# A change to a kernel

A Trainium2 kernel in raw Bass. Each change is traced through the code before it is run; then its result is given, and at the end why.

## The inputs

From the reference program:

~~~python
D_MODEL = 1024
BATCH = 1
SEQ = 256
DEPTH = 1
PLE_DIM = 256
HEAD_DIM = 64
D_MIX = D_MODEL
SB_HEADS = D_MIX // 2 // HEAD_DIM
RET_HEADS = D_MIX // 2 // HEAD_DIM
SB_WIDTH = SB_HEADS * HEAD_DIM
RET_WIDTH = RET_HEADS * HEAD_DIM
D_IN = 3 * SB_WIDTH + 4 * RET_WIDTH
Q_BLOCK = 128
RET_CHUNK = 128
ROPE_BASE = 10000.0
N_EXPERTS = 32
TOP_K = 4
D_EXPERT = D_MODEL
SWIGLU_LIMIT = 7.0
SWIGLU_ALPHA = 1.702
MOE_BLOCK = 128
EPS = 1e-6
DEPTH_2 = 2
CHUNK = 64
N_MIXERS = 2
N_LAYERS_A = (DEPTH_2 + 1) // 2
N_LAYERS_B = DEPTH_2 // 2
SGU_BLOCK = 128
SGU_WIDTH = 2 * D_MODEL
SGU_GROUPS = 16
SGU_GROUP_DIM = SGU_WIDTH // SGU_GROUPS
RWKV_HEAD_DIM = 64
RWKV_HEADS = D_MODEL // RWKV_HEAD_DIM
DECAY_LORA = 64
AAA_LORA = 64
MV_LORA = 32
GATE_LORA = 128
FFN_HIDDEN = 4 * D_MODEL
RMS_EPS = 1e-6
LN_EPS = 1e-5
GN_EPS = 64e-5
_drawn_inputs = setup_inputs
def setup_inputs(seed=0):
    out = dict(first_inputs(seed))
    for name, value in second_inputs(seed + 1).items():
        if name != "x":
            out[name + "_2"] = value
    return out
def setup_inputs(seed=0):
    import zlib
    import numpy as np
    out = dict(_drawn_inputs(seed))
    spreads = {}
    factors = {'sb_q_gain': 3.634,
     'sb_k_gain': 2.885,
     'b_up_gate': 5.627,
     'b_down': 6.476,
     'g_ple_norm': 8.0,
     'sgu_b_in_2': 6.988,
     'sgu_ln_g_2': 5.258,
     'sgu_ln_b_2': 8.0,
     'rwkv_w_lora_a_2': 8.0,
     'rwkv_w_lora_b_2': 8.0,
     'rwkv_a0_2': 7.311,
     'rwkv_k_k_2': 29.043,
     'rwkv_k_a_2': 5.419,
     'rwkv_ln_g_2': 6.317,
     'rwkv_ln_b_2': 28.106}
    for name, (base, spread) in spreads.items():
        noise = np.random.default_rng([zlib.crc32(name.encode()), seed]).standard_normal(out[name].shape)
        drawn = base * np.exp(spread * noise) if base else spread * noise
        out[name] = __import__('jax').numpy.asarray(drawn.astype(out[name].dtype))
    for name, factor in factors.items():
        out[name] = (out[name] * factor).astype(out[name].dtype)
    return out
~~~

## The kernel

This version passes the check below. Parts that the changes do not touch are left out, as marked.

~~~python
from contextlib import ExitStack
import numpy as np
import concourse.bass as bass
from concourse import mybir
F32 = mybir.dt.float32
F32R = mybir.dt.float32r
BF16 = mybir.dt.bfloat16
I32 = mybir.dt.int32
U32 = mybir.dt.uint32
ALU = mybir.AluOpType
ACT = mybir.ActivationFunctionType
AX = mybir.AxisListType
P = 128
T = 256
TC = T // P
D = 1024
KC = D // P
# ... lines 18 to 25 left out
CAP = 64
# ... lines 27 to 31 left out
RING = FRONT + 3
# ... lines 33 to 59 left out
        self.sem, self.n = sem, 0
# ... lines 61 to 64 left out
class Core:
    def __init__(self, nc, dram, out, ctx):
# ... lines 67 to 75 left out
        self.xT = ctx.enter_context(nc.sbuf_tensor("xT", [P, KC, T], F32))
# ... lines 77 to 79 left out
        self.stat = ctx.enter_context(nc.sbuf_tensor("stat", [P, 8], F32))
        self.banks = ctx.enter_context(nc.psum_tensor("banks", [P, 8, BANK], F32))
        self.dve_chain = Chain(ctx.enter_context(nc.semaphore("dve_chain")))
        self.act_chain = Chain(ctx.enter_context(nc.semaphore("act_chain")))
        self.root = ctx.enter_context(nc.sbuf_tensor("root", [P, 2, RH], F32))
    def dve_rstd(self, dve, ins, var, work=None):
        v, chain, n = self.nc.vector, self.dve_chain, var.shape[1]
# ... lines 87 to 96 left out
        def sb(name, shape, dt=F32):
            return es.enter_context(self.nc.sbuf_tensor(name, shape, dt))
        def sem(name):
            self.expert_semaphores.append(self.nc.alloc_semaphore(name))
            return self.expert_semaphores[-1]
# ... lines 102 to 106 left out
        self.number = sb("number", [P, BLOCKS * 2 * CAP])
# ... lines 108 to 117 left out
    def load_up(self, sp, e, q, slot=None, landed=None):
        sp.dma_start(slot or self.slot(UP_SLOT[q]), self.dram["w_up"][bass.ds(e * P, P), q * SLOT:(q + 1) * SLOT]).then_inc(
            landed or self.up_in[q], 16)
    def load_down(self, sp, e, h, slot=None, landed=None):
# ... lines 122 to 145 left out
    def col(self, name, c=0, n=1):
        at = COLS[name][0] + c
        return self.cols[:, at:at + n]
# ... lines 149 to 153 left out
class Norm:
    def __init__(self, core, es, tag, gain, xn, first_bank=0):
# ... lines 156 to 158 left out
        self.by_act = core.semaphore(f"{tag}_by_act")
        self.by_dve = core.semaphore(f"{tag}_by_dve")
    def dve_scales(self, dve, second_squared):
        c, v, chain = self.core, self.core.nc.vector, self.core.dve_chain
# ... lines 163 to 182 left out
    def act_take(self, act):
        c = self.core
        for b in (0, 2):
            act.wait_ge(self.turned, b + 1)
            for k in (2 * b, 2 * b + 1):
                c.nc.scalar.activation(c.xT[:, k, :], self._bank(b)[:, (k % 2) * T:(k % 2 + 1) * T], ACT.Copy,
                                       scale=c.col(self.gain, k)).then_inc(self.by_act, 1)
# ... lines 190 to 196 left out
    def act_high(self, act, high):
        c = self.core
        for k in range(KC):
            act.wait_ge(self.turned, k // 2 + 1)
            c.nc.scalar.activation(high[:, k, :], self._bank(k // 2)[:, (k % 2) * T:(k % 2 + 1) * T], ACT.Copy,
                                   scale=c.col(self.gain, k)).then_inc(self.by_act, 1)
# ... lines 203 to 214 left out
class Turn:
    def __init__(self, core, tag, gain, first_bank):
        self.core, self.gain, self.b0 = core, gain, first_bank
        self.turned = core.semaphore(f"{tag}_turned")
        self.high_done = core.semaphore(f"{tag}_high")
# ... lines 220 to 231 left out
    def act_high(self, act, high, k):
        c = self.core
        act.wait_ge(self.turned, k // 2 + 1)
        c.nc.scalar.activation(high[:, k, :], self._half_bank(k), ACT.Copy,
                               scale=c.col(self.gain, k)).then_inc(self.high_done, 1)
# ... lines 237 to 249 left out
def keep_busy(c, bank, n):
    for i in range(n):
        c.nc.tensor.matmul(c.banks[:, bank, 0:P], c.ident[:, :], c.ident[:, :], start=True, stop=True)
# ... lines 253 to 255 left out
        ins = nc.tensor.matmul(out, lhs[i], rhs[i], start=start and i == 0, stop=stop and i == n - 1)
    return ins
def mixer_stage(c):
# ... lines 259 to 271 left out
    with ExitStack() as es:
        def sb(name, shape, dt=F32):
            return es.enter_context(nc.sbuf_tensor(f"m_{name}", shape, dt))
        def sem(name):
            return c.semaphore(f"m_{name}")
# ... lines 277 to 280 left out
        squares = sb("squares", [P, TC, HW])
# ... lines 282 to 309 left out
        rstd, eps_sq = c.stat[:, 0:TC], c.stat[:, TC:2 * TC]
# ... lines 311 to 341 left out
        with nc.Block() as block:
# ... lines 343 to 385 left out
            def _(pe):
# ... lines 387 to 405 left out
                def scores(bank, keys, queries, p, stop):
                    for cols, rows in ((slice(0, T), slice(0, P)), (slice(T, DIAG), slice(P, T))):
                        for h in (2 * p, 2 * p + 1):
                            ins = nc.tensor.matmul(c.banks[:, bank + h % 2, cols], keys[half(h), p, rows],
                                                   queries[half(h), p, rows.start:T], start=cols.start == 0, stop=stop,
                                                   skip_group_check=True)
                    return ins
                def first(p):
# ... lines 414 to 416 left out
                def second(p):
# ... lines 418 to 421 left out
                    for h in (2 * p, 2 * p + 1):
                        out, s = c.banks[:, Z_B + h % 2, :], soft[:, h, :]
                        nc.tensor.matmul(out[:, P:T], allneg[:, :], s[:, T:DIAG], start=False, stop=False,
                                         skip_group_check=True)
                    for h in (2 * p, 2 * p + 1):
                        out, s = c.banks[:, Z_B + h % 2, :], soft[:, h, :]
                        ins = nc.tensor.matmul(out[:, 0:DIAG], sufsum[:, :], s[:, 0:DIAG], start=False, stop=True,
                                               skip_group_check=True)
                    ins.then_inc(arg_done, 1)
                def values(p):
# ... lines 432 to 439 left out
                    for h in heads:
                        nc.tensor.matmul(out[h][:, P:T], v[h][:, 1, :], w[h][:, T:DIAG], start=True, stop=False,
                                         skip_group_check=True)
                    for h in heads:
                        ins = nc.tensor.matmul(out[h][:, 0:T], v[h][:, 0, :], w[h][:, 0:T], start=False, stop=True,
                                               skip_group_check=True)
# ... lines 446 to 596 left out
            def _(act):
# ... lines 598 to 630 left out
                def take_y(p):
                    act.wait_ge(y_done, p + 1)
                    nc.scalar.activation(yT[:, p, :], c.banks[:, Y_B + p % 2, 0:T], ACT.Copy).then_inc(y_taken, 1)
                def take_values(at, which):
                    act.wait_ge(w_used, (at + 1) * KC)
                    act.wait_ge(rstd_ready, 1)
                    for tc in range(TC):
                        nc.scalar.activation(val[:, which, tc, :], c.banks[:, proj(at, tc), :], ACT.Copy,
                                             scale=rstd[:, tc:tc + 1]).then_inc(v_taken, 1)
# ... lines 640 to 644 left out
                for k in range(KC):
                    act.wait_ge(turned, k // 2 + 1)
                    nc.scalar.activation(x_part[0][:, k, :], c.banks[:, TURN_B + k // 2, (k % 2) * T:(k % 2 + 1) * T],
                                         ACT.Copy, scale=c.col("g_mix", k)).then_inc(x_high, 1)
# ... lines 649 to 698 left out
                for tc in range(TC):
                    nc.scalar.activation(gate[:, tc, :], c.banks[:, proj(6, tc), :], ACT.Silu,
                                         scale=rstd[:, tc:tc + 1]).then_inc(opened, 1)
                act.wait_ge(r_done, PAIRS)
                act.wait_ge(squares_read, 4)
                nc.scalar.activation(squares[:, :, :], c.banks[:, R_B:R_B + TC, :], ACT.Square).then_inc(r_squared, 1)
                for tc in range(TC):
                    act.wait_ge(yb_turned, tc + 1)
                    nc.scalar.activation(yT[:, PAIRS:2 * PAIRS, tc * P:(tc + 1) * P],
                                         c.banks[:, TURN_B + tc, :].rearrange("p (a t) -> p a t", a=PAIRS),
                                         ACT.Copy).then_inc(yb_taken, 1)
            @block.vector
            def _(dve):
# ... lines 712 to 732 left out
                def take_turned(first, g, done, scales):
                    a = g // 2
                    dve.wait_ge(done, g + 1)
                    vec.tensor_scalar(qkT[:, first + a, g % 2 * 2:g % 2 * 2 + 2, :].rearrange("p a b -> p (a b)"),
                                      c.banks[:, TURN_B + g, :], scales[a], None, ALU.mult).then_inc(took_dve, 1)
                def soften(p):
# ... lines 739 to 741 left out
                    vec.scalar_tensor_tensor(soft[:, s, :], positive[:, s, :], 2.0, z, ALU.mult, ALU.subtract).then_inc(
# ... lines 743 to 793 left out
                for k in range(KC):
                    dve.wait_ge(x_high, k // 2 * 2 + 2)
                    vec.scalar_tensor_tensor(x_part[1][:, k, :], c.banks[:, TURN_B + k // 2, (k % 2) * T:(k % 2 + 1) * T],
                                             c.col("g_mix", k), x_part[0][:, k, :], ALU.mult,
                                             ALU.subtract).then_inc(x_low, 1)
# ... lines 799 to 812 left out
                vec.tensor_copy(gain_col[:, 1:2], c.col("sb_k")).then_inc(rstd_ready, 1)
# ... lines 814 to 870 left out
def expert_stage(c):
# ... lines 872 to 874 left out
    with c.experts, ExitStack() as es:
        def sb(name, shape, dt=F32):
            return es.enter_context(nc.sbuf_tensor(name, shape, dt))
        def sem(name):
            return c.semaphore(name)
        c.stage_semaphores += c.expert_semaphores
        y, number, work_list = c.y, c.number, c.work_list
# ... lines 882 to 888 stand in the diff
        logits = sb("logits", [P, TC, E])
        top = sb("top", [P, TC, 8])
# ... lines 891 to 898 left out
        rank = sb("rank", [P, TC, E])
        spreadT = sb("spreadT", [2 * CAP, T])
# ... lines 901 to 903 left out
        bias = sb("bias", [3 * E, 2 * D])
        chooser = sb("chooser", [3 * E, E])
        bias_part = sb("bias_part", [3 * E, 2 * D], BF16)
# ... lines 907 to 917 stand in the diff
        def by_k(x, tc):
            return x[:, tc, :].rearrange("t (k p) -> t k p", k=KC)
        root_done, first_part, rest_done, second_part, third_part = (sem(n) for n in (
            "x_root_done", "first_part", "rest_done", "second_part", "third_part"))
        turned, by_act, squared = (sem(n) for n in ("x_turned", "x_by_act", "x_squared"))
        router_gained = sem("router_gained")
        routed, negated, exped, marked, ones_done, cleared = (sem(n) for n in (
            "routed", "negated", "exped", "marked", "ones_done", "cleared"))
# ... lines 926 to 929 left out
            "bias_in", "bias_split", "bias_rest", "chooser_in"))
        picked, spread_ready, spread_turned, spreadT_ready = (sem(n) for n in (
# ... lines 932 to 937 stand in the diff
            "down_used", "e_y_ready", "chosen_ready", "summed"))
        def listed_at(eng, at, top_value):
# ... lines 940 to 943 left out
        def times(i, m, a):
            if isinstance(i, tuple):
                n, one = i
                return n * (3 * m) + (one * m + a)
            return i * m + a
        with nc.Block() as block:
            @block.sync
            def _(sp):
                def load(e, n, at):
                    if n < UPS:
                        c.load_up(sp, e, n, slots[at], landed[at])
                    else:
                        c.load_down(sp, e, n - UPS, slots[at], landed[at])
                def item(n, one):
                    for s in range(FRONT):
                        if not isinstance(n, int) or one > 1 or s > 2:
                            ago, last = divmod(s - RING, FRONT)
                            if last < UPS:
                                sp.wait_ge(up_used, n * (3 * UPS) + ((one + ago) * UPS + last + 1))
# ... lines 963 to 969 stand in the diff
                        if s < UPS:
# ... lines 971 to 973 left out
                        load(e, s, (FRONT + s) % RING)
# ... lines 975 to 988 left out
            def _(pool):
                pool.wait_ge(c.router_in, 32)
                nc.gpsimd.tensor_tensor(c.w_router[:, :, :], c.w_router[:, :, :],
                                        c.col("g_ffn", 0, KC).unsqueeze(2).to_broadcast([P, KC, E]),
# ... lines 993 to 996 left out
                for lo in (E, CAP + E):
                    nc.gpsimd.memset(y[lo:lo + E, :], 0.0)
                    pool.drain()
                    nc.gpsimd.memset(spreadT[lo:lo + E, :], 0.0)
# ... lines 1001 to 1014 stand in the diff
                                                       start=a == 0 and tc == 0 and k == 0, stop=a == 2 and tc == TC - 1,
                                                       skip_group_check=True)
                    ins.then_inc(gathered, 1)
                def combine(stop):
                    for tc in range(TC):
                        for h in range(2):
                            half = slice(CAP * h, CAP * (h + 1))
                            ins = nc.tensor.matmul(c.banks[:, SUM + 2 * tc + h, :],
# ... lines 1023 to 1039 left out
                def open_sums():
# ... lines 1041 to 1043 left out
                    for i in range(2 * TC):
                        nc.tensor.matmul(c.banks[:, SUM + i, :], nothing[:, 0:P], nothing[:, :], start=True, stop=False)
                    pe.wait_ge(c.b_down_in, 32)
                def weights(i, n):
                    one = i[1] if isinstance(i, tuple) else 0 if isinstance(i, int) else 1
                    lap, at = divmod(FRONT * one + n, RING)
# ... lines 1050 to 1052 left out
                        pe.wait_ge(landed[at], 16)
                    else:
# ... lines 1055 to 1064 stand in the diff
                            turn_gates()
                        if k % 2 == 0:
                            up = weights(i, k // 2)
                        for bank, h, at in quarters:
                            o = (k % 2) * 2 * D + at
                            ins = nc.tensor.matmul(c.banks[CAP * h:CAP * (h + 1), bank, :], xsT[:, k, :],
# ... lines 1071 to 1073 left out
                    pe.wait_ge(chosen_ready, times(i, 1, 1))
                    pe.wait_ge(bias_split, 3)
                    for bank, h, at in quarters:
                        ins = nc.tensor.matmul(c.banks[CAP * h:CAP * (h + 1), bank, :], choose[:, :],
                                               bias_part[:, at:at + BANK], start=False, stop=True)
                    ins.then_inc(up_used, 1)
                    if first:
                        open_sums()
                    pe.wait_ge(y_ready, times(i, 1, 1))
                    pe.wait_ge(spreadT_ready, times(i, 1, 1))
                    combine(False)
                    pe.wait_ge(spread_ready, times(i, 1, 1))
                    for tc in range(TC):
                        ins = nc.tensor.transpose(c.banks[:, DOWN, tc * P:(tc + 1) * P], spread[:, tc, :],
# ... lines 1088 to 1094 stand in the diff
                        ins = nc.tensor.transpose(c.banks[:, TURN, j * P:(j + 1) * P],
                                                  act_h[:, j:BANK:KC // 2], c.ident[:, :])
                    ins.then_inc(h_turned, 1)
                    pe.wait_ge(hT_ready, times(i, 1, 2))
                    pe.wait_ge(spreadT_ready, times(i, 1, 2))
                    for k in range(KC):
                        j, half = k % (KC // 2), k // (KC // 2)
                        at = j * P + half * CAP
                        if j == 0:
                            down = weights(i, UPS + half)
                        for h in range(2):
                            o = j * D + h * BANK
# ... lines 1107 to 1118 left out
                for k in range(KC):
                    pe.wait_ge(by_act, k // 2 + 1)
                    for tc in range(TC):
                        ins = nc.tensor.matmul(c.banks[:, LOGIT, tc * E:(tc + 1) * E], c.xT[:, k, tc * P:(tc + 1) * P],
                                               c.w_router[:, k, :], start=k == 0 and tc == 0, stop=k == KC - 1,
                                               skip_group_check=True)
# ... lines 1125 to 1130 stand in the diff
                    if tc:
                        nc.tensor.matmul(out, ones[:, :], chosen[:, 0, 0, :], start=True, stop=False)
                    ins = nc.tensor.matmul(out, c.upto[:, :], chosen[:, tc, 0, :], start=not tc, stop=True)
                ins.then_inc(ranked, 1)
                for tc in range(TC):
# ... lines 1136 to 1142 stand in the diff
                item(0, True)
                with pe.Fori(0, (E - 2) // 3) as n:
# ... lines 1145 to 1156 left out
            def _(act):
                def item(i):
                    act.wait_ge(glu_ready, i + 1)
                    nc.scalar.activation(sig[:, :], glu[:, :], ACT.Sigmoid, scale=ALPHA).then_inc(sig_ready, 1)
                    act.wait_ge(spread_turned, i + 1)
                    nc.scalar.activation(spreadT[:, :], c.banks[:, DOWN, 0:T], ACT.Copy).then_inc(spreadT_ready, 1)
                    act.wait_ge(h_turned, i + 1)
                    nc.scalar.activation(hT[:, :], c.banks[:, TURN, :], ACT.Copy).then_inc(hT_ready, 1)
                    act.wait_ge(down_used, i * DOWNS + DOWNS)
# ... lines 1166 to 1172 stand in the diff
                    nc.scalar.activation(c.xT[:, 2 * b:2 * b + 2, :].rearrange("p k t -> p (k t)"),
                                         c.banks[:, TURN_X + b, :], ACT.Copy).then_inc(by_act, 1)
                act.wait_ge(root_done, 1)
# ... lines 1176 to 1184 stand in the diff
                                         accum_out=gate_sum[:, tc:tc + 1]).then_inc(exped, 1)
                act.wait_ge(bias_in, 48)
                for i in range(3):
                    if i:
# ... lines 1189 to 1194 stand in the diff
                with act.Fori(1, items) as i:
                    item(i)
# ... lines 1197 to 1210 stand in the diff
                    v.tensor_tensor(bias[at, :], bias[at, :], bias_part[at, :], ALU.subtract).then_inc(bias_rest, 1)
                def summed_hits(pair):
                    chain(dve, v.tensor_tensor(pair[:, :, 0:2, :], pair[:, :, 0:2, :], pair[:, :, 2:4, :], ALU.add))
                def pick_item(e, b):
                    for tc in range(TC):
# ... lines 1216 to 1221 stand in the diff
                                    ALU.mult).then_inc(xs_ready, 1)
                def choose_item(e):
                    v.tensor_copy(choose[:, :], chooser[:, bass.ds(e, 1)].to_broadcast([3 * E, CAP])).then_inc(
                        chosen_ready, 1)
                def item(i, e, b, after, first):
                    if not first:
                        dve.wait_ge(spread_turned, i)
                    for tc in range(TC):
                        ins = v.tensor_scalar(spread[:, tc, :], number[:, bass.ds(b * (2 * CAP), 2 * CAP)],
                                              rank[:, tc, bass.ds(e, 1)], gates[:, tc, bass.ds(e, 1)],
                                              ALU.is_equal, ALU.mult)
                    ins.then_inc(spread_ready, 1)
                    dve.wait_ge(gathered, i + 1)
                    pick_item(*after)
                    dve.wait_ge(up_used, i * UPS + UPS)
                    v.tensor_scalar(glu[:, :], c.banks[:, GLU, :], LIMIT, None, ALU.min).then_inc(glu_ready, 1)
                    v.tensor_scalar(lin[:, :], c.banks[:, LIN, :], LIMIT, -LIMIT, ALU.min, ALU.max).then_inc(
# ... lines 1239 to 1244 left out
                    v.tensor_tensor(act_h[:, :], lin[:, :], sig[:, :], ALU.mult).then_inc(h_ready, 1)
                    choose_item(after[0])
# ... lines 1247 to 1253 stand in the diff
                v.nop().then_inc(root_done, 1)
                dve.wait_ge(c.router_in, 32)
                dve.wait_ge(c.r_const_in, 64)
                dve.wait_ge(routed, 1)
                for tc in range(TC):
                    ins = v.scalar_tensor_tensor(logits[:, tc, :], c.banks[:, LOGIT, tc * E:(tc + 1) * E],
                                                 rstd[:, tc:tc + 1], c.b_router[:, :], ALU.mult, ALU.add)
# ... lines 1261 to 1268 left out
                chain(dve, v.tensor_tensor(hit[:, 0, :, :, :], c.expert_no[:, :].unsqueeze(1).unsqueeze(1).to_broadcast(
                    [P, TC, TOPK, E]), top_f[:, :, 0:TOPK].unsqueeze(3).to_broadcast([P, TC, TOPK, E]), ALU.is_equal))
                v.tensor_tensor(hit[:, 1, :, 0:2, :], hit[:, 0, :, 0:2, :], hit[:, 0, :, 2:4, :], ALU.add)
                chain(dve, v.tensor_scalar(neg_max[:, :], top[:, :, 0], -1.0, None, ALU.mult))
                chain(dve, v.tensor_tensor(chosen[:, :, :, :], hit[:, 1, :, 0:1, :].to_broadcast([P, TC, BLOCKS - 1, E]),
# ... lines 1274 to 1300 stand in the diff
                                           gate_sum[:, :].unsqueeze(2).to_broadcast([P, TC, TOPK]), ALU.mult))
                chain(dve, v.tensor_tensor(hit[:, 1, :, :, :], hit[:, 0, :, :, :],
                                           gate[:, :, :].unsqueeze(3).to_broadcast([P, TC, TOPK, E]), ALU.mult))
                summed_hits(hit[:, 1, :, :, :])
                v.tensor_tensor(gates[:, :, :], hit[:, 1, :, 0, :], hit[:, 1, :, 1, :], ALU.add).then_inc(gates_ready, 1)
                rest_of_bias(1)
# ... lines 1307 to 1315 left out
                dve.wait_ge(gates_turned, 1)
                for lo in (0, CAP):
                    ins = v.tensor_copy(spreadT[lo:lo + E, :], c.banks[lo:lo + E, GATES, 0:T])
                ins.then_inc(gates_taken, 1)
                dve.wait_ge(gates_ready, 1)
                item(0, 0, 0, (1, 0), True)
                items = count(dve)
                with dve.Fori(1, items) as i:
                    item(i, listed_at(dve, i + EXPERT_AT, E - 1), listed_at(dve, i + BLOCK_AT, BLOCKS - 1),
                         (listed_at(dve, i + (EXPERT_AT + 1), E - 1), listed_at(dve, i + (BLOCK_AT + 1), BLOCKS - 1)),
                         False)
                for tc in range(TC):
                    for h in range(2):
                        dve.wait_ge(summed, 2 * tc + h + 1)
                        s = c.x[:, tc, h * BANK:(h + 1) * BANK]
                        v.tensor_tensor(s, s, c.banks[:, SUM + 2 * tc + h, :], ALU.add)
def embedding_stage(c):
# ... lines 1333 to 1337 left out
    with ExitStack() as es:
        def sb(name, shape, dt=F32):
            return es.enter_context(nc.sbuf_tensor(f"p_{name}", shape, dt))
        def sem(name):
            return c.semaphore(f"p_{name}")
# ... lines 1343 to 1351 left out
        rstd, rstd_ready = c.stat[:, 0:TC], sem("rstd_ready")
# ... lines 1353 to 1355 left out
        def low(eng, vec, k):
            eng.wait_ge(w_high, k + 1)
            vec.tensor_tensor(w_part[1][:, k, :], w_raw[:, k, :], w_part[0][:, k, :], ALU.subtract).then_inc(
                w_low[k % 2], 1)
        with nc.Block() as block:
# ... lines 1361 to 1389 left out
            def _(act):
                def high(k):
                    act.wait_ge(gate_in[k // 2], 16)
                    nc.scalar.activation(w_part[0][:, k, :], w_raw[:, k, :], ACT.Copy).then_inc(w_high, 1)
# ... lines 1394 to 1400 left out
                for i in range(2 * TC):
# ... lines 1402 to 1404 left out
                    nc.scalar.activation(opened[:, i % 2, :], c.banks[:, 4 + i, :], ACT.Sigmoid,
                                         scale=rstd[:, i // 2:i // 2 + 1]).then_inc(sig_done, 1)
# ... lines 1407 to 1423 left out
def gating_stage(c):
# ... lines 1425 to 1431 left out
    with ExitStack() as es:
        def sem(name):
            return c.semaphore(name)
        def sb(name, shape, dt=F32):
            return es.enter_context(nc.sbuf_tensor(name, shape, dt))
# ... lines 1437 to 1461 left out
        rstd = c.stat[:, 0:TC]
# ... lines 1463 to 1480 left out
        with nc.Block() as block:
# ... lines 1482 to 1576 left out
            def _(act):
# ... lines 1578 to 1612 left out
                for tc in range(TC):
                    act.wait_ge(v_centred, 1)
                    act.wait_ge(v_square, tc)
                    nc.scalar.activation(centred, v_t[:, tc, :], ACT.Square, bias=mom[:, 0, tc:tc + 1],
                                         accum_out=mom[:, 1, tc:tc + 1]).then_inc(v_square, 1)
# ... lines 1618 to 1662 left out
            def _(dve):
# ... lines 1664 to 1683 left out
                for tc in range(TC):
                    v.tensor_scalar(c.diag[:, tc, :], c.ident[:, :], rstd[:, tc:tc + 1], None, ALU.mult).then_inc(
# ... lines 1686 to 1723 left out
                def low_out(f):
                    dve.wait_ge(w_high, OUT0 + f + 1)
                    v.tensor_tensor(out_place(1, f), out_raw(f), out_place(0, f), ALU.subtract).then_inc(
                        w_low[0], 1)
                def gated(b):
                    dve.wait_ge(s_done, b + 1)
                    bank = c.banks[:, b, :].rearrange("p (g c i) -> p g c i", g=2, c=TC)
# ... lines 1731 to 1735 left out
                def low_y(b):
                    dve.wait_ge(y_high, b + 1)
                    at = slice(2 * b, 2 * b + 2)
                    v.tensor_tensor(y_part[1][:, at, :], uT[:, at, :], y_part[0][:, at, :], ALU.subtract).then_inc(
# ... lines 1740 to 1764 left out
class EmbeddingWeights:
    def __init__(self, core):
        nc, d = core.nc, core.dram
        self.semaphores = []
        def sem(name):
            self.semaphores.append(nc.alloc_semaphore(f"p_{name}"))
            return self.semaphores[-1]
        with ExitStack() as es:
            es.enter_context(nc.sbuf_tensor("p_below_weights", [P, SLOT], F32))
# ... lines 1774 to 1789 left out
class GatingWeights:
    def __init__(self, core):
        nc = core.nc
        self.semaphores = []
        def sem(name):
            self.semaphores.append(nc.alloc_semaphore(f"g_{name}"))
            return self.semaphores[-1]
        with ExitStack() as es:
            es.enter_context(nc.sbuf_tensor("g_below_ring", [P, 4 * 4096], F32))
# ... lines 1799 to 1809 left out
class FeedForwardWeights:
    def __init__(self, core, layer, offset):
        nc, d = core.nc, core.dram
        self.semaphores = []
        def sem(name):
            self.semaphores.append(nc.alloc_semaphore(f"f{layer}_{name}"))
            return self.semaphores[-1]
        with ExitStack() as es:
            if offset:
                es.enter_context(nc.sbuf_tensor(f"f{layer}_below_ring", [P, offset], F32))
# ... lines 1820 to 1836 left out
def ffn_stage(c, layer):
# ... lines 1838 to 1842 left out
    with ExitStack() as es:
        def sb(name, shape, dt=F32):
            return es.enter_context(nc.sbuf_tensor(f"f{layer}_{name}", shape, dt))
        def sem(name):
            return c.semaphore(f"f{layer}_{name}")
# ... lines 1848 to 1880 left out
        with nc.Block() as block:
# ... lines 1882 to 1890 left out
            def _(pe):
# ... lines 1892 to 1896 left out
                def body(i, s, last):
# ... lines 1898 to 1908 left out
                    def down(j):
                        pe.wait_ge(h_low, chunks + (j + 1 + FC))
                        pe.wait_ge(w2_low, chunks + (j + 1))
                        for tc in range(TC):
                            for o in range(2):
                                for n, (h, w) in enumerate(((h_hi, w2_hi), (h_hi, w2_lo), (h_lo, w2_hi))):
                                    ins = nc.tensor.matmul(
                                        c.banks[:, OUT + 2 * tc + o, :], h[:, j, tc * P:(tc + 1) * P],
                                        w[:, j, o * BANK:(o + 1) * BANK], start=False,
                                        stop=last and j == FC - 1 and n == 2)
                                if last and j == FC - 1:
                                    ins.then_inc(out_done, 1)
                        if not (last and j == FC - 1):
# ... lines 1922 to 1931 stand in the diff
            @block.scalar
            def _(act):
                def high1(s, count, j):
# ... lines 1935 to 1938 left out
                    nc.scalar.activation(w1_hi[:, j, :, :], w1_raw[s][:, :, j * P:(j + 1) * P],
                                         ACT.Copy).then_inc(w1_high, 1)
                def high2(s, count, j):
                    act.wait_ge(w2_in[s], count)
                    nc.scalar.activation(w2_hi[:, j, :], w2_raw[s][:, j, :], ACT.Copy).then_inc(w2_high, 1)
# ... lines 1944 to 1952 left out
                def body(i, s, last):
                    chunks = i * (2 * FC) + s * FC
                    nxt, count1, count2 = 1 - s, i * 16 + 16, i * 16 + (16 + 16 * s)
                    def work(j):
# ... lines 1957 to 1961 left out
                        nc.scalar.activation(h_hi[:, j, :], relu[:, j, :], ACT.Square).then_inc(h_high, 1)
# ... lines 1963 to 1972 left out
            def _(dve):
                vec = nc.vector
                def low1(s, count, j):
                    dve.wait_ge(w1_high, count)
                    vec.tensor_tensor(w1_lo[:, j, :, :], w1_raw[s][:, :, j * P:(j + 1) * P], w1_hi[:, j, :, :],
                                      ALU.subtract).then_inc(w1_low, 1)
                def low2(s, count, j):
                    dve.wait_ge(w2_high, count)
                    vec.tensor_tensor(w2_lo[:, j, :], w2_raw[s][:, j, :], w2_hi[:, j, :],
                                      ALU.subtract).then_inc(w2_low, 1)
# ... lines 1983 to 1991 left out
                def body(i, s, last):
# ... lines 1993 to 1997 left out
                    def work(j):
# ... lines 1999 to 2002 left out
                        vec.tensor_tensor(h_lo[:, j, :], square[:, j, :], h_hi[:, j, :], ALU.subtract).then_inc(
# ... lines 2004 to 2021 left out
def rwkv_stage(c):
# ... lines 2023 to 2032 left out
    with ExitStack() as es:
        def sb(name, shape, dt=F32):
            return es.enter_context(nc.sbuf_tensor(f"w_{name}", shape, dt))
        def sem(name):
            return c.semaphore(f"w_{name}")
# ... lines 2038 to 2164 left out
        with nc.Block() as block:
# ... lines 2166 to 2260 left out
            def _(pe):
# ... lines 2262 to 2481 left out
                def y_from_state(*chunks):
                    for h in range(RH):
                        for n in chunks:
                            tc, j = divmod(n, J)
                            ins = nc.tensor.matmul(
# ... lines 2487 to 2489 left out
                                skip_group_check=True)
# ... lines 2491 to 2909 left out
        "number": np.tile(np.tile(np.arange(1, T + 1).reshape(BLOCKS, 1, CAP), (1, 2, 1)).reshape(1, -1), (P, 1)).astype(f32),
# ... lines 2911 to 2918 left out
    def col(v):
        return v.reshape(-1, P).T
# ... lines 2921 to 2929 left out
    rows = {"ret_q": a["ret_q_gain"], "ret_k": a["ret_k_gain"],
            "gn_g": a["ret_gn_gain"], "gn_b": a["ret_gn_bias"], "b_router": a["b_router"], "inv_freq": inv_freq,
            "b_v": a["sgu_b_in_2"][0, SGU:], "ln_g": a["sgu_ln_g_2"], "ln_b": a["sgu_ln_b_2"],
            "b_s": a["sgu_b_s_2"], "final": a["final_norm_g_2"], "rln_g": a["rwkv_ln_g_2"],
            "rln_b": a["rwkv_ln_b_2"]}
# ... lines 2935 to 2962 left out
~~~

## The check

Each version is built for the chip and then run in the instruction-level simulator with its race detector on. The run must end, and the outputs must be finite and agree with the reference within bounds. A version can fail by a data race, a semaphore race, a deadlock, NaN or inf, wrong values, a read of memory that it has not written, or a refusal by the build. The simulator fills memory that was never written with NaN and refuses most reads of bytes that still belong to an earlier tile. The race detector takes semaphore waits and drains, with what follows from them, as order. Queue order serves between TensorE's matmuls and transposes, except in the row-tile case below; on another engine it does not order a compute instruction's write after an earlier compute instruction's read, whatever the distance. It also counts as data races, when nothing orders them, two engines on one PSUM bank and 32-partition quadrant, reads included; two matmuls from different row tiles of one tiling mode into one bank and quadrant; and two Pool instructions in which different Q7 cores both read or both write the same 16 partitions, the cores being counted from each operand's start partition. A wait on an engine's compute instruction covers its earlier compute instructions. Most reads of SBUF or PSUM bytes last written under another tensor's name are refused, padding included.

## Change 1, to the kernel above

~~~diff
--- before.py
+++ after.py
@@ -882,7 +882,8 @@
         more = sb("more_slots", [P, (RING - FRONT) * SLOT])
         slots = [c.slot(i) for i in UP_SLOT + DOWN_SLOT] + [more[:, i * SLOT:(i + 1) * SLOT] for i in range(RING - FRONT)]
         landed = c.up_in + c.down_in + [sem(f"slot_in{i}") for i in range(FRONT, RING)]
-        rest = slots[RING - 1][:, 0:TC * D].rearrange("p (c n) -> p c n", c=TC)
+        squares = slots[RING - 1][:, 0:TC * D].rearrange("p (c n) -> p c n", c=TC)
+        rest = c.xT[:, :, :].rearrange("p k t -> p (k t)").rearrange("p (c n) -> p c n", c=TC)
         parts = sb("parts", [P, 3, TC, D], BF16)
         ones = sb("ones", [P, P])
         nothing = sb("nothing", [1, BANK], BF16)
@@ -907,11 +908,12 @@
         choose = sb("choose", [3 * E, CAP], BF16)
         xsT = sb("xsT", [P, KC, CAP])
         pick = sb("pick", [P, TC, CAP], BF16)
+        first_pick = sb("first_pick", [P, TC, CAP])
         spread = sb("spread", [P, TC, 2 * CAP])
         glu, sig, lin, act_h = (c.xT[:, 2 * i:2 * i + 2, :].rearrange("p k t -> p (k t)") for i in range(4))
         hT = sb("hT", [P, BANK])
         rstd = c.stat[:, 0:TC]
-        GLU, LIN, DOWN, TURN, SUM = 0, 1, 2, 3, 4
+        GLU, LIN, DOWN, TURN, SUM, IDLE = 0, 1, 2, 3, 4, 5
         TURN_X, LOGIT, RANK, EXTRA, GATES = 4, 0, 1, 6, 7
         def rows(x, tc):
             return x[:, tc, :].rearrange("t (p k) -> t k p", k=KC)
@@ -932,6 +934,7 @@
             "picked", "spread_ready", "spread_turned", "spreadT_ready"))
         gathered, xs_ready, up_used, halves_read = (sem(n) for n in (
             "gathered", "xs_ready", "up_used", "halves_read"))
+        half_gathered, half_ready = sem("half_gathered"), sem("half_ready")
         glu_ready, sig_ready, h_ready, h_turned, hT_ready = (sem(n) for n in (
             "glu_ready", "sig_ready", "h_ready", "h_turned", "hT_ready"))
         down_used, y_ready, chosen_ready, summed = (sem(n) for n in (
@@ -963,7 +966,7 @@
                             else:
                                 sp.wait_ge(down_used, n * (3 * DOWNS) + ((one + ago) * DOWNS + last + 1 - UPS))
                         elif s == 2:
-                            sp.wait_ge(third_part, TC)
+                            sp.wait_ge(root_done, 1)
                         load(n * 3 + one, s, (FRONT * one + s) % RING)
                 def late_item(i, e):
                     for s in range(FRONT):
@@ -1001,14 +1004,33 @@
                     pool.drain()
                 nc.gpsimd.memset(nothing[:, :], 0.0).then_inc(cleared, 1)
                 pool.drain()
+                pool.wait_ge(routed, 1)
+                for tc in range(TC):
+                    pool.wait_ge(first_part, tc + 1)
+                    nc.gpsimd.scalar_tensor_tensor(by_k(rest, tc), rows(c.x, tc), rstd[:, tc:tc + 1],
+                                                   by_k(parts[:, 0, :, :], tc), ALU.mult,
+                                                   ALU.subtract).then_inc(rest_done, 1)
+                for tc in range(TC):
+                    pool.wait_ge(second_part, tc + 1)
+                    nc.gpsimd.tensor_tensor(parts[:, 2, tc, :], rest[:, tc, :], parts[:, 1, tc, :],
+                                            ALU.subtract).then_inc(third_part, 1)
             @block.tensor
             def _(pe):
+                def first_gather():
+                    pe.wait_ge(picked, 1)
+                    for bank, ks, done in ((TURN, range(KC // 2), half_gathered), (DOWN, range(KC // 2, KC), gathered)):
+                        for k in ks:
+                            for tc in range(TC):
+                                ins = nc.tensor.matmul(c.banks[:, bank, k * CAP:(k + 1) * CAP], rows(c.x, tc)[:, k, :],
+                                                       first_pick[:, tc, :], start=tc == 0 and k == ks[0],
+                                                       stop=tc == TC - 1, skip_group_check=True)
+                        ins.then_inc(done, 1)
                 def gather(n, first=False):
                     pe.wait_ge(picked, n + 1)
+                    if first:
+                        pe.wait_ge(third_part, TC)
                     for a in range(3):
                         for tc in range(TC):
-                            if first:
-                                pe.wait_ge((first_part, second_part, third_part)[a], tc + 1)
                             for k in range(KC):
                                 ins = nc.tensor.matmul(c.banks[:, TURN, k * CAP:(k + 1) * CAP],
                                                        parts[:, a, tc, k * P:(k + 1) * P], pick[:, tc, :],
@@ -1055,10 +1077,15 @@
                         pe.wait_ge(landed[at], i * 16 + 16 * (lap + 1 + 2 * ((E - 2) // 3) - (E - 1)))
                     return slots[at]
                 def item(i, first):
-                    pe.wait_ge(xs_ready, times(i, 1, 1))
+                    if first:
+                        pe.wait_ge(half_ready, 1)
+                    else:
+                        pe.wait_ge(xs_ready, times(i, 1, 1))
                     pe.wait_ge(halves_read, times(i, 1, 1))
                     quarters = [(bank, h, bank * D + h * BANK) for bank in (GLU, LIN) for h in range(2)]
                     for k in range(KC):
+                        if first and k == KC // 2:
+                            pe.wait_ge(xs_ready, 1)
                         if first and k == 3:
                             finish_list()
                         if first and k == 5:
@@ -1088,7 +1115,7 @@
                                                   c.ident[:, :])
                     ins.then_inc(spread_turned, 1)
                     pe.wait_ge(hT_ready, times(i, 1, 1))
-                    gather(times(i, 1, 1))
+                    gather(times(i, 1, 1), first)
                     pe.wait_ge(h_ready, times(i, 1, 1))
                     pe.wait_ge(xs_ready, times(i, 1, 2))
                     for j in range(KC // 2):
@@ -1125,6 +1152,7 @@
                 ins.then_inc(routed, 1)
                 pe.wait_ge(c.r_const_in, 64)
                 pe.wait_ge(ones_done, 1)
+                keep_busy(c, IDLE, 12)
                 pe.wait_ge(marked, 1)
                 for tc in range(TC):
                     out = c.banks[:, RANK, tc * E:(tc + 1) * E]
@@ -1136,7 +1164,7 @@
                     ins = nc.tensor.matmul(c.banks[0:E3, EXTRA, 0:1], chosen[:, tc, :, :].rearrange("p b e -> p (b e)"),
                                            ones[:, 0:1], start=tc == 0, stop=tc == 1)
                 ins.then_inc(ranked, 1)
-                gather(0, True)
+                first_gather()
                 pe.wait_ge(flagged, 1)
                 nc.tensor.matmul(c.banks[0:E3, EXTRA, 1:2], c.upto[0:E3, 0:E3], flag[:, :], start=True,
                                  stop=True).then_inc(placed, 1)
@@ -1166,7 +1194,7 @@
                     nc.scalar.activation(y[:, :], c.banks[:, DOWN, :], ACT.Copy).then_inc(y_ready, 1)
                 for s in (spreadT_ready, hT_ready, y_ready):
                     act.nop().then_inc(s, 1)
-                nc.scalar.activation(rest[:, 1, :], c.x[:, 1, :], ACT.Square, accum_out=c.stat[:, 1:2]).then_inc(
+                nc.scalar.activation(squares[:, 1, :], c.x[:, 1, :], ACT.Square, accum_out=c.stat[:, 1:2]).then_inc(
                     squared, 1)
                 for b in range(KC // 2):
                     act.wait_ge(turned, b + 1)
@@ -1176,9 +1204,6 @@
                 for tc in range(TC):
                     nc.scalar.activation(by_k(parts[:, 0, :, :], tc), rows(c.x, tc), ACT.Copy,
                                          scale=rstd[:, tc:tc + 1]).then_inc(first_part, 1)
-                for tc in range(TC):
-                    act.wait_ge(rest_done, tc + 1)
-                    nc.scalar.activation(parts[:, 1, tc, :], rest[:, tc, :], ACT.Copy).then_inc(second_part, 1)
                 act.wait_ge(negated, 1)
                 for tc in range(TC):
                     nc.scalar.activation(gate[:, tc, :], top[:, tc, 0:TOPK], ACT.Exp, bias=neg_max[:, tc:tc + 1],
@@ -1189,6 +1214,9 @@
                         act.wait_ge(bias_rest, i)
                     at = slice(0, (3 - i) * E)
                     nc.scalar.activation(bias_part[at, :], bias[at, :], ACT.Copy).then_inc(bias_split, 1)
+                    if i < TC:
+                        act.wait_ge(rest_done, i + 1)
+                        nc.scalar.activation(parts[:, 1, i, :], rest[:, i, :], ACT.Copy).then_inc(second_part, 1)
                 act.wait_ge(gates_taken, 1)
                 item(0)
                 items = count(act)
@@ -1197,14 +1225,6 @@
             @block.vector
             def _(dve):
                 chain, v = c.dve_chain, nc.vector
-                def rest_of(tc):
-                    dve.wait_ge(first_part, tc + 1)
-                    v.scalar_tensor_tensor(by_k(rest, tc), rows(c.x, tc), rstd[:, tc:tc + 1],
-                                           by_k(parts[:, 0, :, :], tc), ALU.mult, ALU.subtract).then_inc(rest_done, 1)
-                def last_part(tc):
-                    dve.wait_ge(second_part, tc + 1)
-                    v.tensor_tensor(parts[:, 2, tc, :], rest[:, tc, :], parts[:, 1, tc, :], ALU.subtract).then_inc(
-                        third_part, 1)
                 def rest_of_bias(i):
                     dve.wait_ge(bias_split, i + 1)
                     at = slice(0, (2 - i) * E)
@@ -1216,6 +1236,16 @@
                         ins = v.tensor_scalar(pick[:, tc, :], number[:, bass.ds(b * (2 * CAP), CAP)],
                                               rank[:, tc, bass.ds(e, 1)], None, ALU.is_equal)
                     ins.then_inc(picked, 1)
+                def pick_first():
+                    for tc in range(TC):
+                        ins = v.tensor_scalar(first_pick[:, tc, :], number[:, 0:CAP], rank[:, tc, 0:1],
+                                              rstd[:, tc:tc + 1], ALU.is_equal, ALU.mult)
+                    ins.then_inc(picked, 1)
+                def take_first(bank, ks, came, ready):
+                    dve.wait_ge(came, 1)
+                    v.tensor_tensor(xsT[:, ks, :], c.banks[:, bank, :].rearrange("p (k s) -> p k s", k=KC)[:, ks, :],
+                                    c.col("g_ffn_rows", 0, KC)[:, ks].unsqueeze(2).to_broadcast([P, KC // 2, CAP]),
+                                    ALU.mult).then_inc(ready, 1)
                 def take_gathered():
                     v.tensor_tensor(xsT[:, :, :], c.banks[:, TURN, :].rearrange("p (k s) -> p k s", k=KC),
                                     c.col("g_ffn_rows", 0, KC).unsqueeze(2).to_broadcast([P, KC, CAP]),
@@ -1247,7 +1277,7 @@
                     dve.wait_ge(gathered, i + 2)
                     take_gathered()
                 v.nop().then_inc(halves_read, 1)
-                chain(dve, v.tensor_tensor_reduce(rest[:, 0, :], c.x[:, 0, :], c.x[:, 0, :], 1.0, 0.0, ALU.mult,
+                chain(dve, v.tensor_tensor_reduce(squares[:, 0, :], c.x[:, 0, :], c.x[:, 0, :], 1.0, 0.0, ALU.mult,
                                                   ALU.add, c.stat[:, 0:1]))
                 dve.wait_ge(squared, 1)
                 c.dve_rstd(dve, v.tensor_scalar(rstd, rstd, 1.0 / D, EPS, ALU.mult, ALU.add), rstd)
@@ -1274,27 +1304,23 @@
                                            hit[:, 1, :, 1:2, :].to_broadcast([P, TC, BLOCKS - 1, E]), ALU.add))
                 v.nop().then_inc(marked, 1)
                 v.nop().then_inc(negated, 1)
-                rest_of(0)
-                rest_of(1)
                 dve.wait_ge(ranked, 1)
                 chain(dve, v.tensor_tensor(rank[:, :, :], c.banks[:, RANK, 0:TC * E].rearrange("p (c e) -> p c e", c=TC),
                                            chosen[:, :, 0, :], ALU.mult))
-                pick_item(0, 0)
+                pick_first()
                 dve.wait_ge(ranked, 2)
                 v.tensor_tensor(flag[:, :], c.banks[0:E3, EXTRA, 0:1], c.extra_col[0:E3, 0:1], ALU.is_gt).then_inc(
                     flagged, 1)
                 dve.wait_ge(chooser_in, 16)
-                last_part(0)
-                last_part(1)
                 choose_item(0)
-                dve.wait_ge(gathered, 1)
-                take_gathered()
-                rest_of_bias(0)
+                take_first(TURN, slice(0, KC // 2), half_gathered, half_ready)
+                take_first(DOWN, slice(KC // 2, KC), gathered, xs_ready)
                 dve.wait_ge(placed, 1)
                 dve.wait_ge(flagged, 1)
                 chain(dve, v.tensor_tensor(place[:, :], c.banks[0:E3, EXTRA, 1:2], flag[:, :], ALU.mult))
                 v.tensor_scalar(spot[:, :], number[0:E3, 0:MAX_EXTRA], place[:, :], None, ALU.is_equal).then_inc(
                     spotted, 1)
+                rest_of_bias(0)
                 dve.wait_ge(exped, TC)
                 chain(dve, v.reciprocal(gate_sum[:, :], gate_sum[:, :]))
                 chain(dve, v.tensor_tensor(gate[:, :, :], gate[:, :, :],
@@ -1922,10 +1948,10 @@
                             ins.then_inc(down_done, 1)
                     up(0)
                     up(1)
+                    down(0)
                     up(2)
-                    down(0)
+                    down(1)
                     up(3)
-                    down(1)
                     down(2)
                     down(3)
                 blocks(pe, body)
~~~

### Trace

**Step 1. The hunks in order.**
1. `squares` takes slot RING-1, and `rest` becomes a view of `c.xT`.
2. `first_pick` is a new fp32 [P, 2, 64] tensor, 512 bytes per partition. IDLE is bank 5.
3. `half_gathered` and `half_ready` are new semaphores.
4. SP's wait before the s == 2 load goes from `third_part` to `root_done`.
5. Pool gains two `scalar_tensor_tensor` (inc `rest_done`) and two `tensor_tensor` (inc `third_part`). PE gains `first_gather`, and `gather` now waits `third_part` only when `first`.
6. `item` waits `half_ready`, then `xs_ready` at k = 4. It passes `first` to `gather`.
7. PE gets `keep_busy(c, IDLE, 12)`, and `first_gather()` replaces `gather(0, True)`.
8. ACT writes its square into `squares`. The `parts[:, 1]` copies move among the bias splits.
9. DVE loses `rest_of` and `last_part`, gains `pick_first` and `take_first`, and `rest_of_bias(0)` moves after `spotted`.
10. The ffn PE order becomes up 0, up 1, down 0, up 2, down 1, up 3, down 2, down 3.

**Step 2. `squares` and the slot load.** DVE writes `squares[:, 0, :]` and ACT writes `squares[:, 1, :]` with `squared`. DVE waits `squared` 1, runs `dve_rstd`, then `v.nop().then_inc(root_done, 1)`. DVE's write goes through `chain`, which waits for it before the nop, so a wait on the nop covers it, and ACT's write is behind `squared`. SP's `wait_ge(root_done, 1)` therefore orders the load over slot RING-1, and neither squares result is read later.

**Step 3. Producing `rest` in `xT`.** ACT writes xT and incs `by_act`. PE waits `by_act`, reads xT in the router matmuls and incs `routed`. Pool waits `routed` 1 before its first write to `rest`, so both the old writes and the old reads are ordered. Pool also reads `rstd`: `first_part` 1 comes from ACT after `root_done` 1, so that is ordered. All Pool operands are SBUF and start at partition 0, and the memsets at partitions 32 and 96 are drained. The Trainium skill does not say whether Pool takes `scalar_tensor_tensor`; nothing printed refuses it.

**Step 4. Pool, ACT, Pool handshake.** Pool writes rest 0 and rest 1 (`rest_done` 1, 2). ACT in the bias loop does i = 0: bias_split 1, wait `rest_done` 1, copy, `second_part` 1. Then i = 1: wait `bias_rest` 1, bias_split 2, wait `rest_done` 2, copy, `second_part` 2. Then i = 2: wait `bias_rest` 2, bias_split 3. Pool reads `rest[:, 0, :]` after second_part 1 and `rest[:, 1, :]` after second_part 2. The values are produced in the right sequence.

**Step 5. `first_gather`.** `picked` reaches 1 through `pick_first`. Bank TURN (3) takes k = 0..3 in columns 0..255; bank DOWN (2) takes k = 4..7 in columns 256..511. Only k = ks[0], tc = 0 starts, which clears the bank's bits. Each later k overwrites at tc = 0 and adds at tc = 1, as the skill's PSUM page describes. Does DVE read a bank PE is writing? It reads TURN after `half_gathered` and DOWN after `gathered` 1, while PE is on another bank. The later transposes into DOWN follow PE's `xs_ready` 1, and the later gather into TURN follows `half_ready` 1. Those reads close.

**Step 6. Counts.** `gathered` becomes 1 here and 2 from gather(1), matching `i + 1` and `i + 2`. `picked` becomes 2 from `pick_item(*after)`, matching n + 1 = 2. `xs_ready` is 1 and then 2. DVE writes `xsT` k = 4..7 while PE may read k = 0..3, which are disjoint bytes.

**Step 7. IDLE bank 5.** ACT reads bank 5 as TURN_X + 1. `keep_busy` follows PE's own waits on all `by_act` counts, so that read is done. SUM reuses the bank with start=True through TensorE, so queue order suffices.

**Step 8. Is the end of `rest`'s life ordered before the next writer of xT?** `glu, sig, lin, act_h` are `c.xT` k pairs 0-1, 2-3, 4-5, 6-7. `rest[:, 0, :]` is elements 0..1023, i.e. `glu` and `sig`; `rest[:, 1, :]` is `lin` and `act_h`. In item 0 DVE writes `glu` and `lin` after `dve.wait_ge(gathered, 1)` and `dve.wait_ge(up_used, UPS)`.
The last `up_used` increment of item 0 is the bias matmul's, behind `pe.wait_ge(bias_split, 3)`. ACT's third bias copy follows its two copies out of `rest`, so ACT's reads are ordered before `glu`. Pool's `rest` writes are ordered too, through `rest_done`.
Pool's reads in `tensor_tensor(parts[:, 2, tc, :], rest[:, tc, :], ...)` come after `second_part`, and their only signal is `third_part`.

**Step 9. Who waits for `third_part`?** The removed lines were SP's wait and the wait in the old gather(0, True), which preceded all of item 0 on PE. The only printed wait left is in `gather(1, first)`. On PE that stands after the item's `up_used`, `combine`, the spread transposes and `spread_turned`. DVE's glu write needs only `up_used` UPS, emitted earlier on PE. `gathered` 1 now comes from `first_gather`, which reads `c.x` and needs no third part. `gates_turned` comes from PE at k = 5, also earlier. ACT waits `gates_taken` and `glu_ready`, neither of which depends on Pool's subtraction.
Thus Pool's read of `rest[:, 0, :]` and DVE's write of `glu` have no path between them; likewise `rest[:, 1, :]` with `lin`, and ACT's `sig` write. The bodies of `finish_list`, `turn_gates` and DVE lines 1307-1315 are left out. Nothing printed there names `third_part`, and Pool issues nothing after it.

**Step 10. Remaining places.** For deadlock: PE's `placed` needs `flagged`, which DVE gives before `take_first`; `spotted` precedes `rest_of_bias(0)`; ACT's `rest_done` waits need only Pool; `bias_rest` 2 comes before DVE's item 0. No cycle shows. `choose` and the later `pick` writes keep their waits. The ffn reorder makes down 0 wait `h_low` and `w2_low` before up 2; the ordering inside `work` is partly left out, and no cycle follows from the printed lines.

**Step 11. Weighing.** The handshakes of the first gather hold. The aliasing of `rest` onto `xT` leaves Pool's last reads unordered against DVE's `glu` and `lin` writes, on every schedule as far as the detector's order goes. The doubts are an unseen wait and Pool's unusual instruction. The forecast is a data race on xT in the first item of the expert stage.

Verdict before the run: it fails with a data race (chance of passing: 21 in 100).

### Result

The version was refused by the build.

~~~text
ValueError: I-1797: Engine Pool is invalid for TensorScalarPtr instruction. Must be DVE. A scalar_tensor_tensor runs only on the Vector engine (DVE), and the compiler refuses the program. Use nc.vector.scalar_tensor_tensor
  line 2986, in kernel: program(nc, dram, out)
  line 2914, in program: stage(core)
  line 991, in expert_stage: @block.gpsimd
  line 1010, in _: nc.gpsimd.scalar_tensor_tensor(by_k(rest, tc), rows(c.x, tc), rstd[:, tc:tc + 1],
~~~

## Trying a fix

The message refuses the Pool `nc.gpsimd.scalar_tensor_tensor` that writes `rest`, at line 1010: its TensorScalarPtr instruction must run on DVE. Change 1 moved that operation from DVE's `rest_of` to Pool; step 3 left the question open. A repair that keeps the work on Pool has to form `x * rstd - parts[:, 0]` from instructions Pool takes. The kernel already issues Pool `tensor_tensor` with a broadcast operand for `w_router`, so a multiply and a subtract serve, with a drain between them because the second reads and overwrites the first's output. The refusal also hides step 9's fault: `third_part` orders nothing before DVE's first `glu` write. A wait in DVE's first item, before `glu`, covers `lin` directly and ACT's `sig` through `glu_ready`.

~~~diff
--- before.py
+++ after.py
@@ -1008,7 +1008,9 @@
                 for tc in range(TC):
                     pool.wait_ge(first_part, tc + 1)
-                    nc.gpsimd.scalar_tensor_tensor(by_k(rest, tc), rows(c.x, tc), rstd[:, tc:tc + 1],
-                                                   by_k(parts[:, 0, :, :], tc), ALU.mult,
-                                                   ALU.subtract).then_inc(rest_done, 1)
+                    nc.gpsimd.tensor_tensor(by_k(rest, tc), rows(c.x, tc),
+                                            rstd[:, tc:tc + 1].unsqueeze(2).to_broadcast([P, KC, P]), ALU.mult)
+                    pool.drain()
+                    nc.gpsimd.tensor_tensor(by_k(rest, tc), by_k(rest, tc), by_k(parts[:, 0, :, :], tc),
+                                            ALU.subtract).then_inc(rest_done, 1)
                 for tc in range(TC):
                     pool.wait_ge(second_part, tc + 1)
@@ -1265,4 +1267,6 @@
                     pick_item(*after)
                     dve.wait_ge(up_used, i * UPS + UPS)
+                    if first:
+                        dve.wait_ge(third_part, TC)
                     v.tensor_scalar(glu[:, :], c.banks[:, GLU, :], LIMIT, None, ALU.min).then_inc(glu_ready, 1)
                     v.tensor_scalar(lin[:, :], c.banks[:, LIN, :], LIMIT, -LIMIT, ALU.min, ALU.max).then_inc(
~~~

Pool now issues only `tensor_tensor`, and the drain orders the product before its in-place subtraction. `first_part` still guards `rstd`, and `rest_done` still counts two. The new DVE wait closes step 9's race without a cycle: `third_part` needs ACT's copies and `bias_rest` 1, which DVE gives before item 0. No space is added. The remaining risks are the double broadcast of `rstd`, and left-out lines around the list, the gates and the ffn reorder, so passing is likely but not sure. Chance of passing: 77 in 100.

The patched version passed the check.

The run confirms the cause: with Pool's operation split the build accepts the program, and the patched version passed in the simulator, not on a chip. "Pool now issues only `tensor_tensor`" is false: its memsets remain. The patch cures the fault and keeps the work on Pool, giving up the single fused instruction. The `third_part` wait was not tested alone, so step 9's race stays unproven by a run; PE could wait before its bias matmul instead.

## Why change 1 failed

A `scalar_tensor_tensor` runs only on the Vector engine, and the build refuses it on any other before ordering is examined; the rule comes from the message. Before the change, `rest_of` issued the same operation through `v`, that is `nc.vector`, which made it legal.

On a chip. The build refuses this version, so no program exists and nothing reaches a chip.

The trace in hindsight. Step 3 went wrong: it passed on with "nothing printed refuses it", closing on the absence of a rule. Printed code gave a warning: every other `scalar_tensor_tensor` shown is issued through `vec` or `v`, while the Pool arithmetic printed before the change is plain `tensor_tensor`. Someone who knows the builder's engine rule would have forecast a refusal by the build. Step 11 named the instruction only as a doubt and ranked the race first, although a refusal by the build comes before any run.

The race of steps 8 and 9 was not run in this version. The patched version adds `dve.wait_ge(third_part, TC)` before the first `glu` write, which orders Pool's last reads of `rest` before that write. Its pass does not show whether the race was there without the wait.

To carry over. When a change moves an instruction to another engine, check first that the engine accepts that exact operation; a `scalar_tensor_tensor` moved from `nc.vector` to `nc.gpsimd` is refused by the build before any ordering matters.
